# A change to a kernel

A Trainium2 kernel in Tile. Each change is traced through the code before it is run; then its result is given, and at the end why.

## The inputs

From the reference program:

~~~python
D_MODEL = 1024
BATCH = 1
SEQ = 1024
DEPTH = 2
CONV_WIDTH_MIX = D_MODEL // 2
CONV_GROUPS = 8
CONV_K = 3
DIFF_HEADS = 4
DIFF_HEAD_DIM = 64
DIFF_WIDTH = DIFF_HEADS * 2 * DIFF_HEAD_DIM
IN_WIDTH = 3 * CONV_WIDTH_MIX + 3 * DIFF_WIDTH
SPLITS = [CONV_WIDTH_MIX, 2 * CONV_WIDTH_MIX, 3 * CONV_WIDTH_MIX,
          3 * CONV_WIDTH_MIX + DIFF_WIDTH, 3 * CONV_WIDTH_MIX + 2 * DIFF_WIDTH]
Q_BLOCK = 128
ROPE_THETA = 10000.0
SUBLN_EPS = 1e-5
RWKV_HEAD = 64
RWKV_HEADS = D_MODEL // RWKV_HEAD
LORA_DECAY = 64
LORA_AAA = 64
LORA_MV = 32
LORA_GATE = 160
GN_EPS = 64e-5
D_FF = 2816
FFN_CONV_K = 3
DN_ALPHA = (2 * DEPTH) ** 0.25
DN_BETA = (8 * DEPTH) ** -0.25
LN_EPS = 1e-5
N_EVEN = (DEPTH + 1) // 2
N_ODD = DEPTH // 2
kernel_name = 'hybrid_shortconv_diffattn_rwkv7_deepnorm'
~~~

The reference program's inputs, by name, type and shape:

~~~text
x: float32 [1, 1024, 1024]
ev_w_in: float32 [1, 1024, 3072]
ev_conv_w: float32 [1, 3, 512]
ev_lam_q1: float32 [1, 64]
ev_lam_k1: float32 [1, 64]
ev_lam_q2: float32 [1, 64]
ev_lam_k2: float32 [1, 64]
ev_subln_g: float32 [1, 128]
ev_w_out: float32 [1, 1024, 1024]
rw_mix: float32 [1, 6, 1024]
rw_w_r: float32 [1, 1024, 1024]
rw_w_k: float32 [1, 1024, 1024]
rw_w_v: float32 [1, 1024, 1024]
rw_w_o: float32 [1, 1024, 1024]
rw_w0: float32 [1, 1024]
rw_w1: float32 [1, 1024, 64]
rw_w2: float32 [1, 64, 1024]
rw_a0: float32 [1, 1024]
rw_a1: float32 [1, 1024, 64]
rw_a2: float32 [1, 64, 1024]
rw_g1: float32 [1, 1024, 160]
rw_g2: float32 [1, 160, 1024]
rw_k_k: float32 [1, 1024]
rw_k_a: float32 [1, 1024]
rw_r_k: float32 [1, 16, 64]
rw_gn_g: float32 [1, 1024]
rw_gn_b: float32 [1, 1024]
rw_v0: float32 [0, 1024]
rw_v1: float32 [0, 1024, 32]
rw_v2: float32 [0, 32, 1024]
ffn_w_up: float32 [2, 1024, 5632]
ffn_conv_w: float32 [2, 3, 5632]
ffn_conv_b: float32 [2, 5632]
ffn_w_down: float32 [2, 2816, 1024]
ln1_g: float32 [2, 1024]
ln1_b: float32 [2, 1024]
ln2_g: float32 [2, 1024]
ln2_b: float32 [2, 1024]
~~~

## The kernel

This version passes the check below. Parts that the changes do not touch are left out, as marked.

~~~python
import itertools
import math
from contextlib import ExitStack
import numpy as np
import concourse.bass as bass
import concourse.tile as tile
from concourse import mybir
from concourse._compat import with_exitstack
F32 = mybir.dt.float32
F32R = mybir.dt.float32r
AF = mybir.ActivationFunctionType
ALU = mybir.AluOpType
AX = mybir.AxisListType
P = 128
T = 1024
D = 1024
KT = D // P
FF = 2816
NC = FF // P
ALPHA = 4.0 ** 0.25
LN_EPS = 1e-5
GN_EPS = 64e-5
SUB_EPS = 1e-5
LAM_INIT = 0.8 - 0.6 * math.exp(-0.0)
DECAY_C = math.exp(-0.5)
NEG = -1.0e30
AHEAD = 1500
# ... lines 28 to 37 left out
NPAR = _n
class Kern:
    def __init__(self, ctx, tc, ins, out):
# ... lines 41 to 44 left out
        self.pu = ctx.enter_context(tc.tile_pool(name="pu", bufs=40))
        self.pw = ctx.enter_context(tc.tile_pool(name="pw", bufs=6))
        self.pr = ctx.enter_context(tc.tile_pool(name="pr", bufs=2))
        self.ph = ctx.enter_context(tc.tile_pool(name="ph", bufs=2))
        self.ps = ctx.enter_context(tc.tile_pool(name="ps", bufs=4))
        self.pc = ctx.enter_context(tc.tile_pool(name="pc", bufs=1))
        self.pA = ctx.enter_context(tc.tile_pool(name="pA", bufs=2, space=bass.MemoryType.PSUM))
        self.pB = ctx.enter_context(tc.tile_pool(name="pB", bufs=4, space=bass.MemoryType.PSUM))
        self.pd = ctx.enter_context(tc.tile_pool(name="pd", bufs=1, space=bass.MemoryType.DRAM))
        self.par = self.pc.tile([P, NPAR], F32, name="par")
        nc.sync.dma_start(self.par, ins["par"])
        self.ident = self.pc.tile([P, P], F32, name="ident")
        nc.sync.dma_start(self.ident, ins["ident"])
        self.mhalf = self.pc.tile([P, 16], F32, name="mhalf")
        nc.vector.memset(self.mhalf, -0.5)
    def nm(self, s):
        self.uid += 1
        return f"{s}_{self.uid}"
    def U(self, s="u", dt=F32, shape=(P, 1024)):
        return self.pu.tile(list(shape), dt, tag="u", name=self.nm(s))
    def W(self, s="w", dt=F32R):
        return self.pw.tile([P, 1024], dt, tag="w", name=self.nm(s))
    def RAW(self, s="raw"):
        return self.pr.tile([P, 1024], F32, tag="raw", name=self.nm(s))
    def H(self, s="h"):
        return self.ph.tile([P, 512], F32, tag="h", name=self.nm(s))
    def S(self, w, s="s", tag=None, bufs=None):
        kw = {"bufs": bufs} if bufs else {}
        return self.ps.tile([P, w], F32, tag=tag or f"s{w}", name=self.nm(s), **kw)
    def A(self, s="psA"):
        return self.pA.tile([P, 1024], F32, tag="A", name=self.nm(s))
    def B(self, s="psB"):
        return self.pB.tile([P, 512], F32, tag="B", name=self.nm(s))
    def pc_(self, name, i=0):
        o, w = _cols[name]
        return self.par[:, o + i:o + i + 1]
    def split(self, raw, hi, lo):
        self.nc.scalar.copy(hi, raw)
        self.nc.vector.tensor_sub(lo, raw, hi.bitcast(F32))
    def load_split(self, src, alloc, s="w"):
        raw = self.RAW()
        self.nc.sync.dma_start(raw, src)
        hi, lo = alloc(s + "h", F32R), alloc(s + "l", F32R)
        self.split(raw, hi, lo)
        return hi, lo
    def mm3(self, ps, ah, al, bh, bl, first, last):
        nc = self.nc
        nc.tensor.matmul(ps, ah, bh, start=first, stop=False)
        nc.tensor.matmul(ps, ah, bl, start=False, stop=False)
        nc.tensor.matmul(ps, al, bh, start=False, stop=last)
    def split_half(self, src, s="x"):
        t = self.U(s, F32R)
        self.nc.scalar.copy(t[:, :512], src)
        self.nc.vector.tensor_sub(t[:, 512:], src, t[:, :512].bitcast(F32))
        return t
    def col_tile(self, ps, wh, wl, xs, h):
        for kt in range(KT):
            ks = slice(kt * P, kt * P + P)
            x = xs[h][kt]
            self.mm3(ps, wh[:, ks], wl[:, ks], x[:, :512], x[:, 512:], kt == 0, kt == KT - 1)
    def ln_stats(self, r):
        nc = self.nc
        st = self.S(12, "bst")
        for j in range(2):
            nc.vector.bn_stats(st[:, j * 6:j * 6 + 6], r[:, j * 512:j * 512 + 512])
        mv = self.S(2, "mv")
        nc.vector.bn_aggr(mv, st)
        rs = self.S(1, "rstd")
        nc.gpsimd.tensor_scalar(rs, mv[:, 1:2], 1.0, LN_EPS, ALU.mult, ALU.add)
        nc.gpsimd.tensor_tensor(rs, rs, self.mhalf[:, 0:1], op=ALU.pow)
        return mv, rs
    def ln_norm(self, r):
        mv, rs = self.ln_stats(r)
        self.nc.vector.tensor_scalar(r, r, mv[:, 0:1], rs, ALU.subtract, ALU.mult)
        return r
    def bc_row(self, src_row, scale=None):
        t = self.U("bc")
        self.nc.sync.dma_start(t, src_row.broadcast_to([P, D]))
        if scale is not None:
            self.nc.gpsimd.tensor_scalar(t, t, scale, 0.0, ALU.mult, ALU.add)
        return t
    def ln_affine(self, dst, z, gbc, bbc, eng):
        eng.tensor_tensor(dst, z, gbc, op=ALU.mult)
        eng.tensor_tensor(dst, dst, bbc, op=ALU.add)
    def to_channels(self, zs, half, gname, bname, xs=None, xf=None):
        nc = self.nc
        hs = slice(half * 512, half * 512 + 512)
        for kt in range(KT):
            ps = self.B("tp")
            for j in range(4):
                nc.tensor.transpose(ps[:, j * P:j * P + P], zs[j][:, kt * P:kt * P + P], self.ident)
            dst = xf[kt][:, hs] if xf is not None else self.H("xfull")
            nc.scalar.activation(dst, ps, AF.Identity, bias=self.pc_(bname, kt), scale=self.pc_(gname, kt))
            if xs is not None:
                x = self.U("x", F32R)
                nc.vector.tensor_copy(x[:, :512], dst)
                nc.vector.tensor_sub(x[:, 512:], dst, x[:, :512].bitcast(F32))
                xs[half].append(x)
    def ffn(self, l, xs, acc, tail):
        nc = self.nc
        wup, wdn = self.ins["wup"], self.ins["wdn"]
        groups = [list(range(2 * i, 2 * i + 2)) for i in range(9)] + [[18, 19, 20, 21]]
        bname, wname = f"f{l}b", f"f{l}w"
        for gi, grp in enumerate(groups):
            gt, wd = [], []
            for c in grp:
                wd.append(self.load_split(wdn[l, c], self.U, "wd"))
                cv = []
                for part in range(2):
                    ct = part * NC + c
                    wh, wl = self.load_split(wup[l, ct], self.W, "wu")
                    ps = self.A("up")
                    for h in range(2):
                        self.col_tile(ps[:, h * 512:h * 512 + 512], wh, wl, xs, h)
                    cc = self.U("cv")
                    nc.scalar.activation(cc, ps, AF.Identity, bias=self.pc_(bname, ct), scale=self.pc_(wname, 88 + ct))
                    nc.vector.scalar_tensor_tensor(cc[:, 1:], ps[:, :T - 1], self.pc_(wname, 44 + ct), cc[:, 1:], ALU.mult, ALU.add)
                    nc.vector.scalar_tensor_tensor(cc[:, 2:], ps[:, :T - 2], self.pc_(wname, ct), cc[:, 2:], ALU.mult, ALU.add)
                    if part == 0:
                        nc.scalar.activation(cc, cc, AF.Silu)
                    cv.append(cc)
                nc.vector.tensor_mul(cv[1], cv[0], cv[1])
                gh, gl = self.U("gh", F32R), self.U("gl", F32R)
                self.split(cv[1], gh, gl)
                gt.append((gh, gl))
            last = gi == len(groups) - 1
            n = len(grp)
            for t in range(8):
                tsl = slice(t * P, t * P + P)
                for dh in range(2):
                    ds_ = slice(dh * 512, dh * 512 + 512)
                    ps = self.B("dn")
                    for i in range(n):
                        self.mm3(ps, gt[i][0][:, tsl], gt[i][1][:, tsl], wd[i][0][:, ds_], wd[i][1][:, ds_], i == 0, i == n - 1)
                    nc.vector.tensor_add(acc[t][:, ds_], acc[t][:, ds_], ps)
                if last:
                    tail(t, acc[t])
    def make_tail(self, gi, bi, row, mode):
        nc = self.nc
        res = {"acc": [], "z": []}
        if mode == "out":
            res["g"], res["b"] = self.bc_row(row[0]), self.bc_row(row[1])
        else:
            res["g"], res["b"] = self.bc_row(row[0], ALPHA), self.bc_row(row[1], ALPHA)
        def tail(t, r):
            z = self.ln_norm(r)
            if mode == "out":
                o = self.U("o")
                self.ln_affine(o, z, res["g"], res["b"], nc.vector if t >= 5 else nc.gpsimd)
                nc.sync.dma_start(self.out[t * P:t * P + P, :], o)
                return
            if t == 0:
                if mode == "hl":
                    res["xs"] = [[], []]
                else:
                    res["xf"] = [self.U("xf") for _ in range(KT)]
            res["z"].append(z)
            an = self.U("acc")
            self.ln_affine(an, z, res["g"], res["b"], nc.gpsimd)
            if mode == "f32":
                nc.sync.dma_start(res["spill"][t], an)
            else:
                res["acc"].append(an)
            if t % 4 == 3:
                zs = res["z"][t - 3:t + 1]
                self.to_channels(zs, t // 4, gi, bi, res.get("xs"), res.get("xf"))
        return tail, res
    def out_proj(self, w, yhl, resid, tail, in_w=3):
        nc = self.nc
        ws = [self.load_split(w[kt], self.W if kt < in_w else self.U, "wo") for kt in range(KT)]
        yield
        for t in range(8):
            r = self.U("res")
            nc.sync.dma_start(r, resid[t])
            for dh in range(2):
                ds_ = slice(dh * 512, dh * 512 + 512)
                ps = self.B("op")
                for kt in range(KT):
                    yh, yl = yhl(kt, t)
                    self.mm3(ps, yh, yl, ws[kt][0][:, ds_], ws[kt][1][:, ds_], kt == 0, kt == KT - 1)
                tail(t, r, dh, ps)
            yield
    def mixer0(self):
        nc, ins = self.nc, self.ins
        xs = [[], []]
        for kt in range(KT):
            raw = self.RAW()
            nc.sync.dma_start(raw, ins["xT"][kt])
            for h in range(2):
                xs[h].append(self.split_half(raw[:, h * 512:h * 512 + 512]))
        cosT = self.U("cos")
        sinT = self.U("sin")
        mneg = self.pc.tile([P, P], F32, tag="sq", name="mneg")
        ones = self.pc.tile([P, 1], F32, name="ones")
        nc.sync.dma_start(cosT, ins["cosT"])
        nc.sync.dma_start(sinT, ins["sinT"])
        nc.sync.dma_start(mneg, ins["mneg"])
        nc.vector.memset(ones, 1.0)
        subg = self.pc.tile([P, 1], F32, name="subg")
        nc.gpsimd.tensor_scalar(subg, self.pc_("subg"), 1.0 - LAM_INIT, 0.0, ALU.mult, ALU.add)
        lamt = self.H("lam")
        lamv = lamt[:, 0:256].rearrange("p (a b) -> p a b", b=64)
        nc.sync.dma_start(lamv, ins["lam"].broadcast_to([P, 4, 64]))
        lam = self.pc.tile([P, 4], F32, name="lam")
        lp = lamt[:, 256:384].rearrange("p (a b) -> p a b", b=64)
        nc.vector.tensor_mul(lp[:, 0, :], lamv[:, 0, :], lamv[:, 1, :])
        nc.vector.tensor_mul(lp[:, 1, :], lamv[:, 2, :], lamv[:, 3, :])
        nc.vector.tensor_reduce(lam[:, 0:2], lp, axis=AX.X, op=ALU.add)
        nc.scalar.activation(lam[:, 0:2], lam[:, 0:2], AF.Exp)
        nc.vector.tensor_sub(lam[:, 2:3], lam[:, 0:1], lam[:, 1:2])
        nc.vector.tensor_scalar(lam[:, 3:4], lam[:, 2:3], 1.0, LAM_INIT, ALU.mult, ALU.add)
        win = ins["win"]
        qk = {}
        vt = {}
        ya, yb = [None] * 4, [None] * 4
        def proj_half(w, h):
            ps = self.B("pj")
            self.col_tile(ps, w[0], w[1], xs, h)
            return ps
        def qk_unit(hd, which):
            w = self.load_split(win[12 + which * 4 + hd], self.W, "wq")
            f, rot = self.U("qf"), self.U("qr")
            for h in range(2):
                ps = proj_half(w, h)
                nc.scalar.activation(f[:, h * 512:h * 512 + 512], ps, AF.Copy, scale=0.125 if which == 0 else 1.0)
                yield
            for b in range(2):
                nc.sync.dma_start(rot[b * 64:b * 64 + 32, :], f[b * 64 + 32:b * 64 + 64, :])
                nc.sync.dma_start(rot[b * 64 + 32:b * 64 + 64, :], f[b * 64:b * 64 + 32, :])
            nc.vector.tensor_mul(f, f, cosT)
            nc.vector.tensor_mul(rot, rot, sinT)
            nc.vector.tensor_add(f, f, rot)
            hi, lo = self.U("qh", F32R), self.U("ql", F32R)
            self.split(f, hi, lo)
            qk[hd, which] = (hi, lo)
            yield
        def v_unit(hd):
            w = self.load_split(win[20 + hd], self.W, "wv")
            f = self.U("vf")
            for h in range(2):
                ps = proj_half(w, h)
                nc.scalar.copy(f[:, h * 512:h * 512 + 512], ps)
                yield
            hi, lo = self.U("vh", F32R), self.U("vl", F32R)
            for h in range(2):
                ps = self.B("vt")
                for j in range(4):
                    t = h * 4 + j
                    nc.tensor.transpose(ps[:, j * P:j * P + P], f[:, t * P:t * P + P], self.ident)
                hs = slice(h * 512, h * 512 + 512)
                nc.scalar.copy(hi[:, hs], ps)
                nc.vector.tensor_sub(lo[:, hs], ps, hi[:, hs].bitcast(F32))
            vt[hd] = (hi, lo)
            yield
        def conv_unit(ct):
            w = self.load_split(win[4 + ct], self.W, "wc")
            c = self.U("cc")
            for h in range(2):
                ps = proj_half(w, h)
                nc.scalar.copy(c[:, h * 512:h * 512 + 512], ps)
                yield
            w = self.load_split(win[8 + ct], self.W, "wc")
            u = self.U("cu")
            for h in range(2):
                ps = proj_half(w, h)
                hs = slice(h * 512, h * 512 + 512)
                nc.vector.tensor_mul(u[:, hs], ps, c[:, hs])
                yield
            nc.scalar.activation(c, u, AF.Identity, scale=self.pc_("conv", 8 + ct))
            nc.vector.scalar_tensor_tensor(c[:, 1:], u[:, :T - 1], self.pc_("conv", 4 + ct), c[:, 1:], ALU.mult, ALU.add)
            nc.vector.scalar_tensor_tensor(c[:, 2:], u[:, :T - 2], self.pc_("conv", ct), c[:, 2:], ALU.mult, ALU.add)
            w = self.load_split(win[ct], self.W, "wc")
            for h in range(2):
                ps = proj_half(w, h)
                hs = slice(h * 512, h * 512 + 512)
                nc.vector.tensor_mul(c[:, hs], ps, c[:, hs])
                yield
            ya[ct] = c
        def softmax_tile(hd, i, ats, sub):
            L = (i + 1) * P
            qh, ql = qk[hd, 0]
            kh, kl = qk[hd, 1]
            zz = self.S(2, "zz")
            pm = []
            for m in range(2):
                ms = slice(m * 64, m * 64 + 64)
                qs = slice(i * P, i * P + P)
                ps = self.A("sc")
                for c0 in range(0, L, 512):
                    cs = slice(c0, min(c0 + 512, L))
                    self.mm3(ps[:, cs], qh[ms, qs], ql[ms, qs], kh[ms, cs], kl[ms, cs], True, True)
                nc.vector.tensor_add(ps[:, i * P:L], ps[:, i * P:L], mneg)
                mx = self.S(1, "mx")
                nc.vector.tensor_reduce(mx, ps[:, :L], axis=AX.X, op=ALU.max, negate=True)
                p = self.U("p")
                nc.scalar.activation(p[:, :L], ps[:, :L], AF.Exp, bias=mx, accum_out=zz[:, m:m + 1])
                pm.append(p)
            rz = self.S(2, "rz")
            nc.vector.reciprocal(rz, zz)
            nc.vector.tensor_mul(rz[:, 1:2], rz[:, 1:2], lam[:, 3:4])
            nc.vector.tensor_scalar(pm[1][:, :L], pm[1][:, :L], rz[:, 1:2], None, ALU.mult)
            nc.vector.scalar_tensor_tensor(pm[0][:, :L], pm[0][:, :L], rz[:, 0:1], pm[1][:, :L], ALU.mult, ALU.subtract)
            for g in range((i + 4) // 4):
                n = min(4, i + 1 - g * 4)
                ps = self.B("at")
                for j in range(n):
                    nc.tensor.transpose(ps[:, j * P:j * P + P], pm[0][:, (g * 4 + j) * P:(g * 4 + j + 1) * P], self.ident)
                psv = ps.rearrange("p (j q) -> p j q", q=P)[:, :n, :]
                hv = ats[0][g].rearrange("p (j q) -> p j q", q=256)[:, :n, sub * P:sub * P + P]
                lv = ats[1][g].rearrange("p (j q) -> p j q", q=256)[:, :n, sub * P:sub * P + P]
                nc.scalar.copy(hv, psv)
                nc.vector.tensor_sub(lv, psv, hv.bitcast(F32))
        def attention(hd, pump):
            ot = self.U("ot")
            yb[hd] = ot
            for qp in range(4):
                ng = (2 * qp + 1) // 4 + 1
                ats = ([self.U("ath", F32R) for _ in range(ng)], [self.U("atl", F32R) for _ in range(ng)])
                for sub in range(2):
                    softmax_tile(hd, 2 * qp + sub, ats, sub)
                    pump()
                vh, vl = vt[hd]
                ps = self.B("oT")
                nj = 2 * qp + 2
                for j in range(nj):
                    o = 0 if j < nj - 1 else P
                    js = slice(j * P, j * P + P)
                    g, b = j // 4, (j % 4) * 256
                    self.mm3(ps[:, o:256], vh[:, js], vl[:, js], ats[0][g][:, b + o:b + 256], ats[1][g][:, b + o:b + 256], j == 0, j == nj - 1)
                nc.scalar.copy(ot[:, qp * 256:qp * 256 + 256], ps[:, :256])
            sq = self.U("sq")
            nc.scalar.activation(sq, ot, AF.Square)
            ps = self.B("ss")
            for t in range(8):
                nc.tensor.matmul(ps[:, t:t + 1], sq[:, t * P:t * P + P], ones, start=True, stop=True)
            rs = self.S(8, "rs")
            nc.vector.tensor_scalar(rs, ps[:, :8], 1.0 / P, SUB_EPS, ALU.mult, ALU.add)
# ... lines 382 to 389 left out
        def seq(*gens):
            for g in gens:
                yield from g
        def run_all(g):
            for _ in g:
                pass
# ... lines 396 to 404 left out
    def token_operand(self, fs):
        ys = [[self.split_half(f[:, h * 512:h * 512 + 512], "y") for f in fs] for h in range(2)]
        def get(kt, t):
            y, o = ys[t // 4][kt], (t % 4) * P
            return y[:, o:o + P], y[:, 512 + o:512 + o + P]
        return get
    def rwkv(self, xf, then):
        nc, ins = self.nc, self.ins
# ... lines 413 to 415 left out
        der = pc.tile([P, 80], F32, name="der")
# ... lines 417 to 423 left out
        ind = pc.tile([P, 2], F32, name="ind")
        nc.sync.dma_start(ind, ins["ind"])
        blk = pc.tile([P, P], F32, tag="sq", name="blk")
        nc.sync.dma_start(blk, ins["blk"])
        msk = pc.tile([P, P], F32, name="msk")
        nc.sync.dma_start(msk, ins["msk"])
        gc = pc.tile([P, 2, 2, 2, 16], F32, name="gc")
        gateS = [pd.tile([4, P, T], F32, name=f"gateS{i}") for i in range(2)]
        rTS = [pd.tile([P, T], F32, name=f"rTS{i}") for i in range(8)]
        boS = [pd.tile([P, T], F32, name=f"boS{i}") for i in range(8)]
        xfS = [pd.tile([P, T], F32, name=f"xfS{i}") for i in range(8)]
        for kt in range(KT):
            nc.sync.dma_start(xfS[kt], xf[kt])
        bvS = [pd.tile([4, P, T], F32, name=f"bvS{i}") for i in range(2)]
        vS = [pd.tile([8, P, 512], F32, name=f"vS{i}") for i in range(2)]
        kS = [[pd.tile([4, P, 2, 512], F32, name=f"kS{q}_{i}") for i in range(2)] for q in range(4)]
        def variant(i, kt, x=None, h=None, eng=None):
            xm = self.U("xm")
            x = xf[kt] if x is None else x
            o, n = (0, T) if h is None else (h * 512, 512)
            nc.scalar.activation(xm[:, :n], x[:, o:o + n], AF.Identity, scale=onem(i * 8 + kt))
            f = 0 if o else 1
            (eng or nc.vector).scalar_tensor_tensor(xm[:, f:n], x[:, o + f - 1:o + n - 1], self.pc_("mix", i * 8 + kt), xm[:, f:n], ALU.mult, ALU.add)
            return xm
        def ahead(items, make, n=2):
            made = []
            for j in range(len(items) + n):
                if j < len(items):
                    made.append(make(items[j]))
                if j >= n:
                    yield items[j - n], made[j - n]
        def split2(src):
            t = self.U("xv", F32R)
            nc.vector.tensor_copy(t[:, :512], src)
            nc.vector.tensor_sub(t[:, 512:], src, t[:, :512].bitcast(F32))
            return t
        def spread(i, src=None):
            xs = [[], []]
            def make(kt):
                x = None
                if src is not None:
                    x = self.U("xf")
                    nc.sync.dma_start(x, src[kt])
                return variant(i, kt, x)
            for kt, xm in ahead(range(KT), make):
                for h in range(2):
                    xs[h].append(split2(xm[:, h * 512:h * 512 + 512]))
                yield
            return xs
        def lora1(steps):
            lws, pss = {}, {}
            for i, js in steps:
                for j in js:
                    lws[j] = self.W("lw", F32)
                    nc.sync.dma_start(lws[j], ins["lo1"][j])
                    pss[j] = [self.B("lo") for _ in range(2)]
            yield
            for kt, xms in ahead(range(KT), lambda kt: [variant(i, kt) for i, _ in steps]):
                for (i, js), xm in zip(steps, xms):
                    for j in js:
                        for h in range(2):
                            nc.tensor.matmul(pss[j][h], lws[j][:, kt * P:kt * P + P], xm[:, h * 512:h * 512 + 512], start=kt == 0, stop=kt == KT - 1)
                yield
            return pss
# ... lines 488 to 511 left out
        def project(xs, w, evac):
            for ct in range(8):
                wh, wl = self.load_split(w[ct], self.W, "wp")
                ps = self.A("pr")
                for h in range(2):
                    self.col_tile(ps[:, h * 512:h * 512 + 512], wh, wl, xs, h)
                    if h == 0:
                        yield
                evac(ct, ps)
                yield
        def drain(gen, n=1000):
            for _ in range(n):
                try:
                    next(gen)
                except StopIteration as e:
                    return e.value
        def r_evac(ct, ps):
            f = self.U("rT")
            nc.scalar.copy(f, ps)
            nc.sync.dma_start(rTS[ct], f)
        xs = [[], []]
        for h in range(2):
            for kt, xm in ahead(range(KT), lambda kt: variant(0, kt, h=h)):
                xs[h].append(split2(xm[:, :512]))
        lo = loras()
        for _ in project(xs, ins["wr"], r_evac):
            drain(lo, 1)
            drain(lo, 1)
        drain(lo)
        xs = drain(spread(2))
        w2a = self.load_split(ins["lo2"][2], self.W, "g2")
        raw = self.RAW()
# ... lines 544 to 560 left out
        def lora2_w(j, lo_first):
            raw = self.RAW()
            nc.sync.dma_start(raw, ins["lo2"][j])
            st, tmp = self.U("l2s", F32R), self.U("l2t", F32R)
            hi, lo = (slice(64, 128), slice(0, 64)) if lo_first else (slice(0, 64), slice(64, 128))
            nc.scalar.copy(tmp, raw)
            nc.scalar.copy(st[hi, :], raw[hi, :])
            nc.vector.tensor_sub(st[lo, :], raw[lo, :], tmp[lo, :].bitcast(F32))
            return st
# ... lines 570 to 578 left out
        def lora2(st, rows, hi, cs):
            pss = []
            for h in range(2):
                hs = slice(h * 512, h * 512 + 512)
                ps = self.B("l2")
                nc.tensor.matmul(ps, st[:, cs], hi[:, hs], start=True, stop=False)
                nc.tensor.matmul(ps, st[rows, cs], hid[rows, hs], start=False, stop=True)
                pss.append(ps)
            return pss
# ... lines 588 to 652 left out
        def k_step(ct, psk):
            if ct == 7:
                xv.append(drain(spread(3, xfS)))
            if parts:
                drain(parts[-1])
            parts.append(k_evac(ct, psk))
            drain(parts[-1], 1)
        for j, _ in enumerate(project(xs, ins["wk"], k_step)):
            if j % 2 == 0 and parts:
                drain(parts[-1], 1)
        drain(parts[-1])
        def v_evac(ct, ps):
            f = self.U("vT")
# ... lines 666 to 682 left out
        ST = pc.tile([P, 2, 256], F32, name="ST")
        nc.gpsimd.memset(ST, 0.0)
        YS = [[pd.tile([P, 1024], F32, name=f"YS{q}_{i}") for i in range(2)] for q in range(4)]
        mbc = [msk[:, j * 64:j * 64 + 64].rearrange("p (o b t) -> p o b t", o=1, b=1).broadcast_to([P, 2, 2, 64]) for j in range(2)]
        Z = [self.W("z", F32) for _ in range(2)]
        for z in Z:
            nc.gpsimd.memset(z, 0.0)
        def prepare1(q, g, u):
            XS, AR, BKT = [], [], []
            tD = pd.tile([2, 32, 32, 32], F32, name=self.nm("tD"))
# ... lines 693 to 726 left out
            G = self.U("G")
# ... lines 728 to 731 left out
            R = self.W("R", F32)
# ... lines 733 to 747 left out
            tT = pd.tile([2, 32, 16, 2, 32], F32, name=self.nm("tT"))
            tU = pd.tile([32, 32, 32], F32, name=self.nm("tU"))
# ... lines 750 to 754 left out
        def prepare2(q, g, u):
            XS, tT, tU = u["XS"], u["tT"], u["tU"]
            TT = self.U("TT")
# ... lines 758 to 763 left out
                nc.sync.dma_start(XS[s].rearrange("p (h t) -> p h t", t=64)[s * 64:s * 64 + 32, :, 0:32],
                                  tU[s * 16:s * 16 + 16].rearrange("h t j -> t h j"))
            u["TT"] = TT
            yield
            pt = self.B("mg")
            pm = self.H("pm")
            lo = [slice(64 * s, 64 * s + 32) for s in range(2)]
            hi = [slice(64 * s + 32, 64 * s + 64) for s in range(2)]
            for h in range(16):
                for s in range(2):
                    a = XS[s][:, h * 64:h * 64 + 64]
                    nc.tensor.matmul(pt[hi[s], h * 32:h * 32 + 32], a[lo[s], 32:64], a[lo[s], 0:32], start=True, stop=True)
            for s in range(2):
                nc.vector.tensor_copy(pm[hi[s], :].rearrange("p (h j a) -> p h j a", a=2, j=16), pt[hi[s], :512].rearrange("p (h a j) -> p h j a", a=2, j=16))
            yield
            pt = self.B("mg")
            for h in range(16):
                for s in range(2):
                    nc.tensor.matmul(pt[lo[s], h * 32:h * 32 + 32], pm[hi[s], h * 32:h * 32 + 32], TT[hi[s], h * 64 + 32:h * 64 + 64], start=True, stop=True)
            for s in range(2):
                nc.scalar.copy(tv[lo[s], :, 32:64], pt[lo[s], :].rearrange("p (h t) -> p h t", t=32))
            yield
            XV = []
            RB = self.U("rb")
            for s in range(2):
                pairs = kS[q][g][2 * s:2 * s + 2, :, 0, :].rearrange("i (h p) t -> p (i h) t", h=2)
                nc.sync.dma_start(XS[s][half(s), :].rearrange("p (n t) -> p n t", n=4), pairs[:, :, 0:256])
                xv = self.U("xv")
                nc.sync.dma_start(xv[half(1 - s), :].rearrange("p (c v) -> p c v", c=4),
                                  vS[g][2 * q:2 * q + 2, :, s * 256:s * 256 + 256].rearrange("t (a s) v -> s (t a) v", a=2))
                nc.sync.dma_start(RB[half(s), :].rearrange("p (n t) -> p n t", n=4), pairs[:, :, 256:512])
                XV.append(xv)
            u["XV"], u["RB"] = XV, RB
            yield
        hot = lambda: self.tc.high_priority(AHEAD)
        heads = [(n, s, half(s), ((n // 2) * 8 + (n % 2) * 4) * 64, (n // 2) * 512 + (n % 2) * 64) for n in range(4) for s in range(2)]
        def chunks(work, pump):
            ps_ = self.A("sq")
            po_ = self.B("po")
            at = []
            for w, (i, c) in enumerate(work):
                (q, g), u = units[i], U_[i]
                if c == 0:
                    u["O"] = self.U("O")
                    for s in range(2):
                        nc.scalar.copy(u["XV"][s][half(s), 0:256], ST[half(s), g, :])
                at.append((q, g, u, c, ps_[:, w * 512:w * 512 + 512], po_[:, w * 256:w * 256 + 256]))
            xss = []
            with hot():
                for q, g, u, c, ps, po in at:
                    for n, s, F, o, _ in heads:
                        nc.tensor.matmul(ps[F, n * 64:n * 64 + 64], u["XS"][s][:, o + c * 64:o + c * 64 + 64], u["XV"][s][:, c * 256 + n * 64:c * 256 + n * 64 + 64], start=True, stop=True)
                    xs = self.S(256, "xs")
                    nc.scalar.copy(xs, ps[:, 0:256])
                    xss.append(xs)
            for w, (q, g, u, c, ps, po) in enumerate(at):
                for n, s, F, _, _ in heads:
                    nc.tensor.matmul(po[F, n * 64:n * 64 + 64], u["RB"][F, n * 256 + c * 64:n * 256 + c * 64 + 64], u["XV"][s][F, c * 256 + n * 64:c * 256 + n * 64 + 64], start=w == 0 and n == 0, stop=False)
            pump()
            with hot():
                for (q, g, u, c, ps, po), xs in zip(at, xss):
                    for n, s, F, o, _ in heads:
                        nc.tensor.matmul(ps[F, 256 + n * 64:320 + n * 64], u["TT"][F, o + c * 64:o + c * 64 + 64], xs[F, n * 64:n * 64 + 64], start=True, stop=True)
                    for s in range(2):
                        nc.scalar.copy(u["XV"][s][half(s), c * 256:c * 256 + 256], ps[half(s), 256:512])
            pump()
            with hot():
                for q, g, u, c, ps, po in at:
                    if q == 3 and c == 3:
                        continue
                    for n, s, F, _, o in heads:
                        nc.tensor.matmul(ps[F, n * 64:n * 64 + 64], u["BKT"][s][:, o + c * P:o + c * P + 64], u["XV"][s][:, c * 256 + n * 64:c * 256 + n * 64 + 64], start=True, stop=True)
                    sm = self.S(256, "sm")
                    nc.vector.tensor_add(sm, ps[:, 0:256], ST[:, g, :])
                    gv = lambda F: gc[F, g, :, :, 4 * q + c:4 * q + c + 1].rearrange("p a h o -> p (a h) o").broadcast_to([F.stop - F.start, 4, 64])
                    v4 = lambda ap: ap.rearrange("p (n v) -> p n v", v=64)
                    if c < 3:
                        for s in range(2):
                            F = half(s)
                            nc.vector.tensor_tensor(v4(u["XV"][s][F, c * 256 + 256:c * 256 + 512]), v4(sm[F, :]), gv(F), op=ALU.mult)
                    eng = nc.gpsimd if c < 3 else nc.vector
                    eng.tensor_tensor(v4(ST[:, g, :]), v4(sm), gv(slice(0, P)), op=ALU.mult)
            pump()
            for w, (q, g, u, c, ps, po) in enumerate(at):
                for n, s, F, o, _ in heads:
                    nc.tensor.matmul(po[F, n * 64:n * 64 + 64], u["AR"][s][:, o + c * 64:o + c * 64 + 64], u["XV"][s][:, c * 256 + n * 64:c * 256 + n * 64 + 64], start=False, stop=w == len(at) - 1 and n == 3)
            for q, g, u, c, ps, po in at:
                nc.scalar.copy(u["O"][:, c * 256:c * 256 + 256], po)
            pump()
        def finish(q, g, O):
            bv, gt = self.RAW("bv"), self.RAW("gt")
            for t, src in ((bv, bvS), (gt, gateS)):
                nc.sync.dma_start(t.rearrange("p (i t) -> p i t", i=4), src[g][:, :, q * 256:q * 256 + 256].rearrange("i p t -> p i t"))
            Ov = O.rearrange("p (h v) -> p h v", v=64)
            mu = self.S(16, "gmu")
            nc.vector.tensor_reduce(mu, Ov, axis=AX.X, op=ALU.add)
            nc.vector.tensor_scalar(mu, mu, 1.0 / 64, None, ALU.mult)
            bc = lambda t: t.rearrange("p (h o) -> p h o", o=1).broadcast_to([P, 16, 64])
            nc.gpsimd.tensor_tensor(Ov, Ov, bc(mu), op=ALU.subtract)
            yield
            Y = self.W("Y", F32)
            nc.scalar.activation(Y, O, AF.Square)
            vr = self.S(16, "gvr")
            nc.vector.tensor_reduce(vr, Y.rearrange("p (h v) -> p h v", v=64), axis=AX.X, op=ALU.add)
            nc.vector.tensor_scalar(vr, vr, 1.0 / 64, GN_EPS, ALU.mult, ALU.add)
            nc.gpsimd.tensor_tensor(vr, vr, self.mhalf, op=ALU.pow)
            nc.gpsimd.tensor_tensor(Ov, Ov, bc(vr), op=ALU.mult)
            yield
            for i in range(2):
                pt = self.B("yt")
                for c in range(4):
                    nc.tensor.transpose(pt[:, c * P:c * P + P], O[:, c * 256 + i * P:c * 256 + i * P + P], self.ident)
                for s in range(2):
                    pr = 2 * s + i
                    kt = 4 * g + pr
                    nc.scalar.activation(Y[:, pr * 256:pr * 256 + 256].rearrange("p (c t) -> p c t", t=64), pt.rearrange("p (c s t) -> p c s t", s=2, t=64)[:, :, s, :],
                                         AF.Identity, scale=self.pc_("gng", kt), bias=self.pc_("gnb", kt))
                yield
            nc.gpsimd.tensor_tensor(Y, Y, bv, op=ALU.add)
            nc.gpsimd.tensor_tensor(Y, Y, gt, op=ALU.mult)
            nc.sync.dma_start(YS[q][g], Y)
            yield
        units = [(q, g) for q in range(4) for g in range(2)]
        n_u = len(units)
        U_ = [{} for _ in range(n_u)]
        none = iter(())
        p1 = lambda i: prepare1(*units[i], U_[i]) if i < n_u else none
        p2 = lambda i: prepare2(*units[i], U_[i]) if i < n_u else none
        def chain(*gens):
            for gen in gens:
                yield from gen
        second = p2(0)
        pre = chain(p1(0), itertools.islice(second, 3), p1(1), second)
        vgen = project(xv[0], ins["wv"], v_evac)
        for ct in range(8):
            drain(vgen, 1)
            drain(pre, 2)
            drain(vgen, 1)
            drain(pre, 1)
        drain(vgen)
        drain(pre)
        hl = {}
        def get(kt, t):
            q, g = t // 2, kt // 4
            if (q, g) not in hl:
                hi, lo = self.U("yh", F32R), self.U("yl", F32R)
                raw = lo.bitcast(F32)
                nc.sync.dma_start(raw, YS[q][g])
                self.split(raw, hi, lo)
                hl[q, g] = hi, lo
            h, l = hl[q, g]
            o = (kt % 4) * 256 + (t % 2) * P
            return h[:, o:o + P], l[:, o:o + P]
        after = then(get)
        tail = none
        for i in range(n_u + 1):
            g1, g2, tl = p1(i + 2), p2(i + 1), tail
            count = [0]
            def pump():
                p = count[0]
                count[0] += 1
                if p in (0, 4, 5, 6):
                    drain(g2, 1)
                drain(g1, 1)
                if p in (0, 2, 4, 5, 7):
                    drain(tl, 1)
                if i == n_u and p == 4:
                    drain(after, 1)
            for h in range(2):
                chunks(([(i - 1, 2 + h)] if i else []) + ([(i, h)] if i < n_u else []), pump)
                if i == n_u - 1 and h == 0:
                    drain(after, 1)
            drain(tl)
            drain(g2)
            drain(g1)
            tail = finish(*units[i - 1], U_[i - 1]["O"]) if i else none
        for _ in range(5):
            drain(tail, 1)
            drain(after, 1)
        drain(tail)
        drain(after)
def build(tc, ins, out, stop=None):
    with ExitStack() as ctx:
        k = Kern(ctx, tc, ins, out)
        nc = k.nc
        def res_tail(alpha, tail):
            def f(t, r, dh, ps):
                ds_ = slice(dh * 512, dh * 512 + 512)
                nc.vector.scalar_tensor_tensor(r[:, ds_], r[:, ds_], alpha, ps, ALU.mult, ALU.add)
                if dh == 1:
                    tail(t, r)
            return f
        y0 = k.mixer0()
        tail, r0 = k.make_tail("l0g", "l0b", (ins["lng"][0:1, :], ins["lnb"][0:1, :]), "hl")
        x = ins["x"]
        for _ in k.out_proj(ins["wout"], y0, [x[t * P:t * P + P, :] for t in range(8)], res_tail(ALPHA, tail)):
            pass
        if stop == "m0":
            for t in range(8):
                nc.sync.dma_start(out[t * P:t * P + P, :], r0["acc"][t])
            return
        if stop == "f0":
            tail, r1 = k.make_tail("l1g", "l1b", (ins["lng"][1:2, :], ins["lnb"][1:2, :]), "out")
            k.ffn(0, r0["xs"], r0["acc"], tail)
            return
        tail, r1 = k.make_tail("l1g", "l1b", (ins["lng"][1:2, :], ins["lnb"][1:2, :]), "f32")
        r1["spill"] = [k.pd.tile([P, D], F32, name=f"resS{t}") for t in range(8)]
        k.ffn(0, r0["xs"], r0["acc"], tail)
        r2 = {}
        def mix_out(get):
            tail, res = k.make_tail("l2g", "l2b", (ins["lng"][2:3, :], ins["lnb"][2:3, :]), "hl")
            yield from k.out_proj(ins["wo"], get, r1["spill"], res_tail(1.0, tail), in_w=0)
            r2.update(res)
        k.rwkv(r1["xf"], mix_out)
        if stop == "m1":
            for t in range(8):
                nc.sync.dma_start(out[t * P:t * P + P, :], r2["acc"][t])
            return
        tail, _ = k.make_tail(None, None, (ins["lng"][3:4, :], ins["lnb"][3:4, :]), "out")
        k.ffn(1, r2["xs"], r2["acc"], tail)
def pack(inputs):
    f = {n: np.asarray(v) for n, v in inputs.items()}
    o = {}
    x = f["x"][0]
    o["x"] = np.ascontiguousarray(x)
    o["xT"] = np.ascontiguousarray(x.T).reshape(KT, P, T)
    def cols(w):
        n = w.shape[1] // P
        return np.ascontiguousarray(w.reshape(KT, P, n, P).transpose(2, 1, 0, 3)).reshape(n, P, KT * P)
    o["win"] = cols(f["ev_w_in"][0])
    o["wout"] = np.ascontiguousarray(f["ev_w_out"][0]).reshape(KT, P, D)
    o["wup"] = np.stack([cols(f["ffn_w_up"][l]) for l in range(2)])
    o["wdn"] = np.ascontiguousarray(f["ffn_w_down"]).reshape(2, NC, P, D)
    for n, s in (("wr", "rw_w_r"), ("wk", "rw_w_k"), ("wv", "rw_w_v")):
        o[n] = cols(f[s][0])
    o["wo"] = np.ascontiguousarray(f["rw_w_o"][0]).reshape(KT, P, D)
    def lo1(w, reps):
        w = np.concatenate([w] * reps, axis=1)
        w = np.concatenate([w, w[:, :P - w.shape[1]]], axis=1) if w.shape[1] < P else w
        return np.ascontiguousarray(w.reshape(KT, P, P).transpose(1, 0, 2)).reshape(P, KT * P)
    g1, g2 = f["rw_g1"][0], f["rw_g2"][0]
    o["lo1"] = np.stack([lo1(f["rw_w1"][0], 2), lo1(f["rw_a1"][0], 2), lo1(g1[:, :P], 1), lo1(g1[:, P:], 4)])
    o["lo2"] = np.stack([np.concatenate([f["rw_w2"][0]] * 2), np.concatenate([f["rw_a2"][0]] * 2), g2[:P],
                         np.concatenate([g2[P:]] * 4)])
    par = np.zeros((P, NPAR), np.float32)
    def put(name, a):
        a = np.asarray(a).reshape(-1, P).T
        c, w = _cols[name]
        assert a.shape[1] == w, (name, a.shape)
        par[:, c:c + w] = a
    put("conv", f["ev_conv_w"][0])
    put("subg", f["ev_subln_g"][0])
    for l in range(2):
        put(f"f{l}w", f["ffn_conv_w"][l])
        put(f"f{l}b", f["ffn_conv_b"][l])
    put("mix", f["rw_mix"][0])
    for n, s in (("w0", "rw_w0"), ("a0", "rw_a0"), ("kk", "rw_k_k"), ("ka", "rw_k_a"), ("rk", "rw_r_k"),
                 ("gng", "rw_gn_g"), ("gnb", "rw_gn_b")):
        put(n, f[s][0])
    lng = np.stack([f["ln1_g"][0], f["ln2_g"][0], f["ln1_g"][1], f["ln2_g"][1]])
    lnb = np.stack([f["ln1_b"][0], f["ln2_b"][0], f["ln1_b"][1], f["ln2_b"][1]])
    o["lng"], o["lnb"] = lng, lnb
    for i in range(3):
        put(f"l{i}g", lng[i])
        put(f"l{i}b", lnb[i])
    o["par"] = par
    o["lam"] = np.stack([f["ev_lam_q1"][0], f["ev_lam_k1"][0], f["ev_lam_q2"][0], f["ev_lam_k2"][0]])[None]
    o["ident"] = np.eye(P, dtype=np.float32)
    pw = (10000.0 ** (np.arange(0, 64, 2) / 64.0)).astype(np.float32)
    inv = np.float32(1.0) / pw
    ang = (np.arange(T, dtype=np.float32)[:, None] * inv[None, :]).astype(np.float64)
    c, s = np.cos(ang).astype(np.float32).T, np.sin(ang).astype(np.float32).T
    o["cosT"] = np.ascontiguousarray(np.concatenate([c, c, c, c]))
    o["sinT"] = np.ascontiguousarray(np.concatenate([-s, s, -s, s]))
    i = np.arange(P)
    o["mneg"] = np.where(i[None, :] <= i[:, None], 0.0, NEG).astype(np.float32)
    o["ind"] = (i[:, None] // 64 == np.arange(2)[None, :]).astype(np.float32)
    o["blk"] = (i[:, None] // 64 == i[None, :] // 64).astype(np.float32)
    s_, t_ = i[:, None] % 64, i[None, :] % 64
    o["msk"] = np.where(i[None, :] < 64, s_ < t_, s_ <= t_).astype(np.float32)
    o["cmask"] = (np.arange(T)[None, :] % 64 != 0).astype(np.float32)
    return {n: np.ascontiguousarray(v) for n, v in o.items()}
def kernel(**inputs):
    import concourse.bacc as bacc
    from concourse.bass_utils import run_bass_kernel_spmd
    arrays = pack(inputs)
    nc = bacc.Bacc("TRN2", target_bir_lowering=False, num_devices=1)
    ins = {n: nc.dram_tensor(n, a.shape, mybir.dt.from_np(a.dtype), kind="ExternalInput").ap() for n, a in arrays.items()}
    out = nc.dram_tensor("out", (T, D), F32, kind="ExternalOutput").ap()
    with tile.TileContext(nc, schedule_with_timeline_sim=True) as tc:
        build(tc, ins, out)
    r = run_bass_kernel_spmd(nc, [arrays], core_ids=[0])
    return r.results[0]["out"].reshape(1, T, D)
~~~

## The check

Each version is built for the chip and then run in the instruction-level simulator with its race detector on. The run must end, and the outputs must be finite and agree with the reference within bounds. A version can fail by a data race, a semaphore race, a deadlock, NaN or inf, wrong values, a read of memory that it has not written, or a refusal by the build. The simulator fills memory that was never written with NaN and refuses most reads of bytes that still belong to an earlier tile. Tile gives a tile its slot at its first write; tiles of one tag take their slots in the order in which the code first writes them, while other ready work may be reordered; a deadlock over slots is found when the kernel is built.

## Change 1, to the kernel above

~~~diff
--- before.py
+++ after.py
@@ -222,8 +222,10 @@
                 for kt in range(KT):
                     yh, yl = yhl(kt, t)
                     self.mm3(ps, yh, yl, ws[kt][0][:, ds_], ws[kt][1][:, ds_], kt == 0, kt == KT - 1)
-                tail(t, r, dh, ps)
-            yield
+                    if kt % 4 == 3:
+                        if kt == KT - 1:
+                            tail(t, r, dh, ps)
+                        yield
     def mixer0(self):
         nc, ins = self.nc, self.ins
         xs = [[], []]
@@ -916,6 +918,8 @@
             return h[:, o:o + P], l[:, o:o + P]
         after = then(get)
         tail = none
+        steps = {(7, p): 1 for p in range(6, 10)}
+        steps.update({(8, p): 1 + p % 2 for p in range(10)})
         for i in range(n_u + 1):
             g1, g2, tl = p1(i + 2), p2(i + 1), tail
             count = [0]
@@ -927,8 +931,7 @@
                 drain(g1, 1)
                 if p in (0, 2, 4, 5, 7):
                     drain(tl, 1)
-                if i == n_u and p == 4:
-                    drain(after, 1)
+                drain(after, steps.get((i, p), 0))
             for h in range(2):
                 chunks(([(i - 1, 2 + h)] if i else []) + ([(i, h)] if i < n_u else []), pump)
                 if i == n_u - 1 and h == 0:
~~~

### Trace

1. Hunks in order.
 - `out_proj`: the per-`t` yield becomes a yield at kt 3 and kt 7 of each `dh`; `tail` moves inside the kt loop. It touches PSUM tag B ("op"), tag "u" (res, yh, yl, acc) and the callers' step counts.
 - `rwkv`: a new dict `steps`, keyed (i, p).
 - `pump`: `drain(after, steps.get((i, p), 0))` replaces one step at i == 8, p == 4.

2. Is `tail` still called once per half? kt runs 0..7. At kt=3 there is only a yield; at kt=7 the call is followed by a yield. Each t gives four yields, so 32 plus the one after the weight loads is 33. `build` iterates the mixer call to its end, and the last `drain(after)` allows 1000. `res_tail` sees dh 0, then dh 1, both after the final `stop`. The arithmetic is unchanged.

3. Which keys are reached? `chunks` pumps four times and is called twice per i, so p is 0..7; keys 8 and 9 never match. The load step comes at i=7 after h=0 (after p=3). Then (7,6) and (7,7) give one each; i=8 gives 1,2,1,2,1,2,1,2 = 12. That is 14 steps, ending at t=3, dh=0, kt=7. The five-trip loop adds 15..19, ending at t=4, dh=1, kt=3.

4. Is any `YS[q][g]` read before its writer? Unit j's `finish` is created at the end of iteration j+1 and drained in j+2.
 - (7,6): t=0, units 0 and 1, done by i=3.
 - (8,4): t=2, units 2 and 3, done by i=5.
 - Trip 3 of the last loop: t=4, units 4 and 5; unit 5's store is traced at (7,7).
 - t=6 needs units 6 and 7. Unit 6 is drained in i=8, and `drain(tail)` precedes `drain(after)`.
 Every load follows its store in the code, and the framework orders accesses to the DRAM tile.

5. "op" now stays open over a yield. Can another group clear its bits? At (7,6) it holds kt 0..3; `po`, "yt" and the A tiles are written before kt 4..7. The Trainium skill's PSUM page confines `first_mm` clearing to the bank of the output × its quadrants. "op" is [P,512] F32, one full bank, and live tiles are distinct slots. The partial sum survives.

6. Do four B slots suffice? For i=7 and 8, `p1` and `p2` give `none`, so no "mg" tile. Live: `po` 1, "op" 1, "yt" 1, three of four. In the last loop, "tp" of t=3 starts after "op" is consumed. No B shortage.

7. Tag "u" in the new window. XS, AR and BKT allocations are left out; taken as two each, a unit holds 11.
 - (7,6): unit 6 has AR, XV, O (5); unit 7 has 11; weights 16; bc 2: 34. Adding res and a yh/yl pair gives 37.
 - (7,7): unit 6 keeps only O; 35 with four y tiles.
 - (8,1): acc0 and res1 give 37. At (8,2) BKT7 is free: 35.
 - (8,3): 36, then 32 once q=0's four y tiles end.
 - (8,6): about 34; (8,7): about 30.
 These stay below 40. From t=5 on, the order of "u" first writes is that of the earlier version.

8. RAW has two slots: does the earlier `after` work make a cycle? At i=7, p=0, `finish(5)` takes bv and gt and frees them at its fifth step, p=7. The weight loads, traced after p=3, need RAW, so weights wait for that step. Now res, yh and "op" of (7,6) queue behind the weights in tags "u" and B. Does `finish(5)` need a slot behind them? Its "yt" tiles are first written at p=4 and p=5, before "op"; its Y is in W; its fifth step has two gpsimd ops and a store, with no new tile. The h=1 chunk's `po` precedes "op" too, and O6, O7 are already first written. `get` loads into `lo.bitcast(F32)`, not RAW. So the wait runs one way only. In i=8, `finish(6)` takes RAW after the eight weight loads, which no longer wait on anything later.

9. Smaller pools: `ln_stats` uses tags s12, s2, s1; `finish` uses s16; chunks s256. Tails are complete within a step, so no small tile is held over a yield. H serves only `to_channels` here.

10. Names: `pump` reads `i`, `after` and `steps` after they are bound. `drain(after, 0)` does nothing. No operand changes shape or memory.

11. Riskiest is the early "op" and yh at (7,6), behind weights that wait for RAW. The fifth step of `finish` closes it, as it takes no new tile. No race or wrong value follows from the printed lines; what remains is slot slack partly hidden in `prepare1`. The forecast is a pass.

Verdict before the run: it passes the check (chance of passing: 88 in 100).

### Result

The version passed the check.

## Why change 1 passed

A near version produced NaN or inf:

~~~text
NonfiniteError: YS3_1_10812 has 131072 nan elements, 100%
~~~

From that version to this one:

~~~diff
--- before.py
+++ after.py
@@ -920,5 +920,5 @@
         tail = none
         steps = {(7, p): 1 for p in range(6, 10)}
-        steps.update({(8, p): 2 for p in range(10)})
+        steps.update({(8, p): 1 + p % 2 for p in range(10)})
         for i in range(n_u + 1):
             g1, g2, tl = p1(i + 2), p2(i + 1), tail
@@ -943,5 +943,5 @@
         for _ in range(5):
             drain(tail, 1)
-            drain(after, 3)
+            drain(after, 1)
         drain(tail)
         drain(after)
~~~

The easiest place to break was the order in the program between the store of the last unit's output and its read. `finish` for unit (3,1) stores with `nc.sync.dma_start(YS[q][g], Y)` in its fifth step, so in trip 5 of `for _ in range(5)`. `get` loads that tile when `out_proj` reaches t=6, kt=4. That is step 26, counting four steps per t after the weight loads.

Here 2 steps run at i=7 and 12 at i=8. The five `drain(after, 1)` bring 19, in t=4. `drain(tail)` then stands before `drain(after)`, so the load of `YS[3][1]` is traced after its store.

The near version ran 2 + 16 = 18 steps before that loop. With `drain(after, 3)`, trip 3 covered steps 25 to 27, so step 26 loaded `YS[3][1]` two trips before its store. The message names `YS3_1`, 100% NaN, and 131072 = 128 × 1024, the whole unwritten tile.

The rule comes from the code's trace order and the check's NaN fill: a dependency is built only on a write already traced. By count, `drain(after, 3)` alone would fail in trip 4 (14 + 12 = 26), while two steps per pump with `drain(after, 1)` would reach only 23; neither was run.

On a chip. No chip run of this version is shown, and a pass in the simulator leaves that open.

The trace in hindsight. Step 4 decided it, on the counts of step 3: 14 steps, then 15 to 19, with `drain(tail)` before `drain(after)`. It left unstated that unit 7's store falls in trip 5 and its first read at step 26.

Step 5 is false in "`po`, "yt" and the A tiles are written before kt 4..7". Between (7,6) and (7,7) only `po` is written; the fifth `finish` step has no "yt", and no A tile is written there. At i=8 such interleaving does occur (A before (8,1), "yt" before the step at (8,5)), and the separate bank still closes it.

Step 7 guessed allocations hidden in `prepare1`; the pass settles the doubt over slots, as it does the RAW doubt of step 8.

To carry over. When a change splits a generator into finer steps or alters how many are drained, count the steps to the first read of each DRAM tile and check that the step that stores it is traced earlier.
